# A change to a kernel

A Trainium2 kernel in Tile for eight cores. Each change is traced through the code before it is run; then its result is given, and at the end why.

## The inputs

From the reference program:

~~~python
D_MODEL = 1024
BATCH = 1
SEQ = 512
DEPTH = 1
EXPAND = 2
D_MIX = EXPAND * D_MODEL
HEAD_DIM = 64
D_SSM = D_MIX // 2
D_ATT = D_MIX - D_SSM
H_SSM = D_SSM // HEAD_DIM
H_ATT = D_ATT // HEAD_DIM
SSM_GROUPS = 2
SSM_HPG = H_SSM // SSM_GROUPS
D_STATE = 128
CONV_K = 4
CONV_DIM = D_SSM + 2 * SSM_GROUPS * D_STATE
SSD_CHUNK = 128
DT_MIN = 0.001
DT_MAX = 0.1
ATT_BLOCK = 128
N_EXPERT_GROUPS = 4
EXPERTS_PER_GROUP = 8
N_EXPERTS = N_EXPERT_GROUPS * EXPERTS_PER_GROUP
D_EXPERT = D_MODEL // 4
TOP_K_IN_GROUP = 2
EPS = 1e-6
OFF_Z = 0
OFF_XBC = OFF_Z + D_SSM
OFF_DT = OFF_XBC + CONV_DIM
OFF_Q = OFF_DT + H_SSM
OFF_K = OFF_Q + D_ATT
OFF_V = OFF_K + D_ATT
OFF_F = OFF_V + D_ATT
IN_COLS = OFF_F + H_ATT
kernel_name = "hybrid_ssd_fox_hmoe"
_drawn_inputs = setup_float32
def setup_float32(seed: int = 0) -> dict:
    key = jax.random.key(0)
    ks = jax.random.split(key, 24)
    f32 = jnp.float32
    nrm = lambda k, shp, sc: (jax.random.normal(k, shp, f32) * sc).astype(f32)
    gain = lambda k, shp: 1.0 + 0.05 * jax.random.normal(k, shp, f32)
    dt0 = jnp.exp(jax.random.uniform(ks[5], (DEPTH, H_SSM), f32, np.log(DT_MIN), np.log(DT_MAX)))
    return {
        "x": jax.random.normal(ks[0], (BATCH, SEQ, D_MODEL), f32),
        "norm_mix_w": gain(ks[1], (DEPTH, D_MODEL)),
        "w_in": nrm(ks[2], (DEPTH, D_MODEL, IN_COLS), D_MODEL ** -0.5),
        "conv_w": nrm(ks[3], (DEPTH, CONV_K, CONV_DIM), CONV_K ** -0.5),
        "conv_b": nrm(ks[4], (DEPTH, CONV_DIM), 0.01),
        "dt_bias": dt0 + jnp.log(-jnp.expm1(-dt0)),
        "a_log": jnp.log(jax.random.uniform(ks[6], (DEPTH, H_SSM), f32, 1.0, 16.0)),
        "d_skip": gain(ks[7], (DEPTH, H_SSM)),
        "ssm_norm_w": gain(ks[8], (DEPTH, D_SSM)),
        "q_norm_w": gain(ks[9], (DEPTH, HEAD_DIM)),
        "k_norm_w": gain(ks[10], (DEPTH, HEAD_DIM)),
        "fox_f_bias": 3.0 + 0.5 * jax.random.normal(ks[11], (DEPTH, H_ATT), f32),
        "att_out_norm_w": gain(ks[12], (DEPTH, D_ATT)),
        "w_out": nrm(ks[13], (DEPTH, D_MIX, D_MODEL), D_MIX ** -0.5),
        "norm_ffn_w": gain(ks[14], (DEPTH, D_MODEL)),
        "w_router_group": nrm(ks[15], (DEPTH, D_MODEL, N_EXPERT_GROUPS), D_MODEL ** -0.5),
        "b_router_group": nrm(ks[16], (DEPTH, N_EXPERT_GROUPS), 0.01),
        "w_router_expert": nrm(ks[17], (DEPTH, D_MODEL, N_EXPERTS), D_MODEL ** -0.5),
        "b_router_expert": nrm(ks[18], (DEPTH, N_EXPERTS), 0.01),
        "w_expert_gate": nrm(ks[19], (DEPTH, N_EXPERTS, D_MODEL, D_EXPERT), D_MODEL ** -0.5),
        "w_expert_up": nrm(ks[20], (DEPTH, N_EXPERTS, D_MODEL, D_EXPERT), D_MODEL ** -0.5),
        "w_expert_down": nrm(ks[21], (DEPTH, N_EXPERTS, D_EXPERT, D_MODEL), D_EXPERT ** -0.5),
    }
def setup_float32(seed=0):
    import zlib
    import numpy as np
    out = dict(_drawn_inputs(seed))
    spreads = {}
    factors = {'conv_b': 4.764, 'b_router_group': 7.827, 'b_router_expert': 6.448}
    for name, (base, spread) in spreads.items():
        noise = np.random.default_rng([zlib.crc32(name.encode()), seed]).standard_normal(out[name].shape)
        drawn = base * np.exp(spread * noise) if base else spread * noise
        out[name] = __import__('jax').numpy.asarray(drawn.astype(out[name].dtype))
    for name, factor in factors.items():
        out[name] = (out[name] * factor).astype(out[name].dtype)
    return out
def setup_inputs():
    return {k: jnp.asarray(v).astype(jnp.bfloat16) for k, v in setup_float32(0).items()}
~~~

## The kernel

This version passes the check below. Parts that the changes do not touch are left out, as marked.

~~~python
from concourse import mybir
import concourse.bass as bass
from concourse.masks import make_identity, make_block_diagonal
C8 = ("core_a", "core_b", "hbm")
A = mybir.AluOpType
F = mybir.ActivationFunctionType
AX = mybir.AxisListType
bf = mybir.dt.bfloat16
f32 = mybir.dt.float32
i32 = mybir.dt.int32
EPS = 1e-6
NEG = -1e30
SLOTS = 64
def input_shard_spec():
    return {}
def kernel(tc, ins, outs):
    nc = tc.nc
    V, S, G, PE, SP = nc.vector, nc.scalar, nc.gpsimd, nc.tensor, nc.sync
    G8 = [list(range(8))]
    with (
        tc.sbuf_pool(name="sb", bufs=1) as pool,
        tc.sbuf_pool(name="wk", bufs=2) as wk,
        tc.psum_pool(name="ps", bufs=7) as pp,
        tc.manual_schedule(engines={mybir.EngineType.PE, mybir.EngineType.Activation, mybir.EngineType.DVE,
                                    mybir.EngineType.SP}),
    ):
        def T(shape, dt, name):
            return pool.tile(shape, dt, name=name, tag=name)
        def W(shape, dt, tag):
            return wk.tile(shape, dt, name=tag, tag=tag)
        def PS():
            return pp.tile([128, 512], f32, name="ps", tag="ps")
        def PSB():
            return pp.tile([128, 1024], bf, name="psb", tag="ps")
        prA = T([8, 128], bf, "prA")
        SP.dma_start(out=prA[:], in_=ins["norm_mix_w"][0].rearrange("(k c) -> k c", c=128))
        xall = pool.tile([128, 4, 1024], bf, name="xall", tag="bigA")
        for b in range(4):
            SP.dma_start(out=xall[:, b, :], in_=ins["x"][0, b * 128:(b + 1) * 128, :])
        S.preload_act_table_set("natural_log_exp_and_others")
        ident = T([128, 128], bf, "ident")
        make_identity(nc, ident[:])
        ones = T([128, 128], bf, "ones")
        V.memset(ones[:], 1.0)
        half = T([128, 512], bf, "half")
        V.memset(half[:], 0.5)
        pid = SP.partition_id()
        pidg = G.partition_id()
        pida = S.partition_id()
        pidv = V.partition_id()
        pidp = PE.partition_id()
        hp = T([128, 4, 2], bf, "hp")
        for j, nm in enumerate(("dt_bias", "a_log", "fox_f_bias", "d_skip")):
            S.dma_start(out=hp[:, j, :], in_=ins[nm][0:1, bass.ds(pida * 2, 2)].to_broadcast([128, 2]))
        Wi = ins["w_in"][0].rearrange("(k p) c -> p k c", p=128)
        wbig = pool.tile([128, 4, 8, 128], bf, name="wbig", tag="bigC")
        wqk = T([128, 2, 8, 128], bf, "wqk")
        wvd = T([128, 8, 132], bf, "wvd")
        def load_block(t, off, grp=False):
            o = ((pid // 4) * 128 + off) if grp else (pid * 128 + off)
            SP.dma_start(out=t, in_=Wi[:, :, bass.ds(o, 128)])
            return t
        wq = load_block(wqk[:, 0], 2576)
        wkk = load_block(wqk[:, 1], 3600)
        load_block(wvd[:, :, 0:128], 4624)
        SP.dma_start(out=wvd[:, :, 128:130], in_=Wi[:, :, bass.ds(pid * 2 + 2560, 2)])
        SP.dma_start(out=wvd[:, :, 130:132], in_=Wi[:, :, bass.ds(pid * 2 + 5648, 2)])
        wB = load_block(wbig[:, 1], 2048, grp=True)
        wC = load_block(wbig[:, 2], 2304, grp=True)
        wx = load_block(wbig[:, 0], 1024)
        wz = load_block(wbig[:, 3], 0)
        pr = T([64, 128], bf, "pr")
        V.memset(pr[:], 0.0)
        pr2 = T([24, 128], bf, "pr2")
        for j, nm in enumerate(("ssm_norm_w", "att_out_norm_w", "norm_ffn_w")):
            SP.dma_start(out=pr2[8 * j:8 * j + 8, :], in_=ins[nm][0].rearrange("(k c) -> k c", c=128))
        goff = (pidg // 4) * 128
        offs_c = [pidg * 128, goff + 1024, goff + 1280]
        for j, nm in enumerate(("q_norm_w", "k_norm_w")):
            G.dma_start(out=pr[36 + j:37 + j, :].rearrange("p (r c) -> p r c", r=2),
                        in_=ins[nm][0:1, :].unsqueeze(1).to_broadcast([1, 2, 64]))
        for j in range(3):
            G.dma_start(out=pr[24 + 4 * j:28 + 4 * j, :], in_=ins["conv_w"][0][:, bass.ds(offs_c[j], 128)])
        for j in range(3):
            G.dma_start(out=pr[40 + j:41 + j, :], in_=ins["conv_b"][0:1, bass.ds(offs_c[j], 128)])
        Wo = ins["w_out"][0].rearrange("(k p) c -> p k c", p=128)
        woS = T([128, 8, 1024], bf, "woS")
# ... lines 88 to 90 left out
        for dh in range(2):
            SP.dma_start(out=xres[dh * 64:(dh + 1) * 64, :],
                         in_=ins["x"][0][bass.ds(pid * 64, 64), dh * 512:(dh + 1) * 512])
        nfw = T([128, 512], bf, "nfw")
        for dh in range(2):
            SP.dma_start(out=nfw[dh * 64:(dh + 1) * 64, :],
                         in_=ins["norm_ffn_w"][0:1, dh * 512:(dh + 1) * 512].to_broadcast([64, 512]))
        xs = pool.tile([128, 3, 128], bf, name="xs", tag="yw0")
        rec = T([128, 8, 3, 128], bf, "rec")
        eps = T([128, 2], f32, "eps")
        V.memset(eps[:, 0:1], EPS)
        V.memset(eps[:, 1:2], 4 * EPS)
        dps = pp.tile([128, 512], f32, name="dps", tag="dummy", bufs=1)
        def warm(n):
            for _ in range(n):
                PE.matmul(dps[:], ones[:], half[:], start=True, stop=True)
        warm(4)
        ptp = PSB()
        PE.transpose(ptp[:, 0:8], prA[:], ident[0:8, 0:8])
        pcA = T([128, 8], f32, "pcA")
        V.tensor_copy(pcA[:], ptp[:, 0:8])
        hTa = pool.tile([128, 6, 515], bf, name="hTa", tag="bigB")
# ... lines 113 to 115 left out
        def hTk(k, sl=slice(0, 512)):
            sl = slice(sl.start + 3, sl.stop + 3) if isinstance(sl, slice) else sl
            return hTa[:, k, sl] if k < 6 else hTb[:, k - 6, sl]
        rs = T([128, 4], f32, "rs")
        ssq = T([128, 4], f32, "ssq")
        def sqx(b):
            junk = W([128, 1024], bf, "junk")
            S.activation(junk[:], xall[:, b, :], F.Square, accum_out=ssq[:, b:b + 1])
        sqx(0)
        for b in range(4):
            tp = PSB()
            for k in range(8):
                PE.transpose(tp[:, k * 128:(k + 1) * 128], xall[:, b, k * 128:(k + 1) * 128], ident[:])
# ... lines 129 to 146 left out
        U = T([128, 128], bf, "U")
        G.affine_select(out=U[:], in_=ones[:], compare_op=A.is_ge, fill=0.0, base=0,
                        pattern=[[1, 128]], channel_multiplier=-1)
        SU = T([128, 128], bf, "SU")
        G.affine_select(out=SU[:], in_=ones[:], compare_op=A.is_gt, fill=0.0, base=0,
                        pattern=[[1, 128]], channel_multiplier=-1)
        SL = T([128, 128], bf, "SL")
        G.affine_select(out=SL[:], in_=ones[:], compare_op=A.is_gt, fill=0.0, base=0,
                        pattern=[[-1, 128]], channel_multiplier=1)
# ... lines 156 to 165 left out
        def proj(w):
            ps = PS()
            for k in range(8):
                PE.matmul(ps[:], w[:, k, :], hTk(k), start=(k == 0), stop=(k == 7))
            return ps
# ... lines 171 to 177 left out
        def sqr(ps):
            sq = W([128, 512], bf, "sq")
            S.activation(sq[:], ps[:], F.Square)
            return sq
# ... lines 182 to 201 left out
        for i in range(2):
            V.tensor_tensor(dtv[:, 2 * i:2 * i + 2],
                            pv[i][:, 0:264].rearrange("p (b c) -> p b c", b=2)[:, :, 128:132]
                            .rearrange("p b (j h) -> p b j h", j=2),
                            rs[:, 2 * i:2 * i + 2].unsqueeze(2).unsqueeze(3).to_broadcast([128, 2, 2, 2]), A.mult)
        V.tensor_tensor(dtf[:], dtf[:], hpf[:, 0:4:2, :].unsqueeze(2).to_broadcast([128, 2, 4, 2]), A.add)
        nab = T([128, 2, 4, 2], f32, "nab")
        V.scalar_tensor_tensor(nab[:], dtf[:], -1.0, dtf[:], A.mult, A.min)
# ... lines 210 to 216 left out
        for j in range(3):
            for k in range(4):
                (V if j else G).tensor_scalar(diag[:, j, k, :], ident[:], pc[:, 24 + 4 * j + k:25 + 4 * j + k], 0.5, A.mult, A.mult)
        for b in range(4):
            o = pv[b // 2][:, (b % 2) * 132:(b % 2) * 132 + 132]
            S.activation(va[:, b, :, 0:64], o[:, 0:128].rearrange("p (h d) -> p h d", h=2), F.Copy,
                         scale=rs[:, b:b + 1])
        def ssum(sq):
            ss = PS()
            PE.matmul(ss[:], bones[:], sq[:], start=True, stop=False, skip_group_check=True)
            for b in range(4):
                PE.matmul(ss[:, b * 128:(b + 1) * 128], rme[:, b:b + 1].to_broadcast([128, 128]), ident[:],
                          start=False, stop=True, skip_group_check=True)
            return ss
        ssq_ = ssum(sqq)
# ... lines 232 to 235 left out
        rB = rBp[:, 3:515]
        qa = [T([128, 512], bf, f"qa{h}") for h in range(2)]
        ka = [T([128, 512], bf, f"ka{h}") for h in range(2)]
        for h in range(2):
            G.memset(qa[h][64:96, :], 1.0)
        def rsq(ss):
            rq = W([128, 512], f32, "lq")
            S.activation(rq[:], ss[:], F.Ln, scale=1.0 / 64)
            S.activation(rq[:], rq[:], F.Exp, scale=-0.5)
            return rq
        def qkn(ps, rq, dst, wcol):
            for h in range(2):
                s64 = slice(h * 64, (h + 1) * 64)
                V.scalar_tensor_tensor(dst[h][0:64, :], ps[s64, :], wcol[s64, :], rq[s64, :], A.mult, A.mult)
        XT = T([128, 512], bf, "XT")
        def conv_a(w):
            ps = proj(w)
            u = W([128, 515], bf, "u")
            G.memset(u[:, 0:3], 0.0)
            V.tensor_tensor(u[:, 3:515], ps[:], rB, A.mult)
            return u
        psbc = PS()
        toff = (pidp % 4) * 128
        for j, w in enumerate((wB, wC)):
            for k in range(8):
                PE.matmul(psbc[:, j * 131:(j + 1) * 131], w[:, k, :], hTk(k, bass.ds(toff, 131)),
                          start=(k == 0), stop=(k == 7))
        ubc = T([128, 2, 131], bf, "ubc")
        V.tensor_tensor(ubc[:], psbc[:, 0:262].rearrange("p (j t) -> p j t", j=2),
                        rBp[:, bass.ds((pidv % 4) * 128, 131)].unsqueeze(1).to_broadcast([128, 2, 131]), A.mult)
        nA = T([128, 2], f32, "nA")
        S.activation(nA[:], hpf[:, 1, :], F.Exp)
# ... lines 268 to 274 left out
        spl = T([128, 2, 4, 2], f32, "spl")
        V.scalar_tensor_tensor(spl[:, 0], dtf[:, 0], 0.0, l1[:, 0], A.max, A.add)
        V.scalar_tensor_tensor(spl[:, 1], dtf[:, 1], 0.0, l1[:, 1], A.min, A.subtract)
        dt = spl[:, 0]
        al = T([128, 2, 4, 2], f32, "al")
        V.scalar_tensor_tensor(al[:, 0], spl[:, 0], -1.0, nA[:].unsqueeze(1).to_broadcast([128, 4, 2]), A.mult, A.mult)
        V.tensor_scalar(al[:, 1], spl[:, 1], -1.0, None, A.mult)
        alh = T([128, 2, 4, 2], bf, "alh")
# ... lines 283 to 286 left out
        for h in range(2):
            for i, hl in enumerate((alh, all_)):
                t = T([128, 4, 128], bf, f"aU{h}{i}")
                G.tensor_tensor(t[:], U[:].unsqueeze(1).to_broadcast([128, 4, 128]),
                                hl[:, 0, :, h:h + 1].to_broadcast([128, 4, 128]), A.mult)
                aU[h, i] = t[:].rearrange("p b l -> p (b l)")
        def qkn1(ps, rq, dst, wcol, h):
            s64 = slice(h * 64, (h + 1) * 64)
            V.scalar_tensor_tensor(dst[h][0:64, :], ps[s64, :], wcol[s64, :], rq[s64, :], A.mult, A.mult)
        kw = pc[:, 37:38]
        qkn1(psq, rqq, qa, qw[:], 0)
        ux = conv_a(wx)
        cps = PS()
        n = 0
        for hl in (alh, all_):
            src = hl[:, 1].rearrange("p b h -> p (b h)")
            for (m, j) in [(U, 0), (ones, 1), (ones, 2), (ones, 3)]:
                PE.matmul(cps[:, 2 * j:8], m[:], src[:, 0:8 - 2 * j], start=(n == 0), stop=(n == 7),
                          skip_group_check=True)
                n += 1
        sps = PS()
        for (j, m) in ((0, U), (1, SL), (2, ones)):
            for hl in (alh, all_):
                PE.matmul(sps[:, 8 * j:8 * j + 8], m[:], hl[:, 0].rearrange("p b h -> p (b h)"),
                          start=(hl is alh), stop=(hl is all_))
        kc = T([128, 4, 2, 32], bf, "kc")
        G.memset(kc[:], 0.0)
        G.memset(kc[:, :, :, 2:4], 1.0)
        cv = cps[:, 0:8].rearrange("p (b h) -> p b h", b=4)
        V.tensor_copy(kc[:, :, :, 0], cv)
        V.tensor_tensor(kc[:, :, :, 1], cv, kc[:, :, :, 0], A.subtract)
        esc = T([128, 3, 4, 2], f32, "esc")
        S.activation(esc[:].rearrange("p a b h -> p (a b h)"), sps[:, 0:24], F.Exp)
        cbc_ = PS()
        for j in range(2):
            for k in range(4):
                PE.matmul(cbc_[:, j * 128:(j + 1) * 128], diag[:, j + 1, k, :], ubc[:, j, k:k + 128],
                          start=(k == 0), stop=(k == 3))
        cp2 = PS()
        for k in range(4):
            PE.matmul(cp2[:], diag[:, 0, k, :], ux[:, k:k + 512], start=(k == 0), stop=(k == 3))
        thb = T([128, 2, 128], bf, "thb")
        BTc = T([128, 128], bf, "BTc")
        for j in range(2):
            S.activation(thb[:, j, :], cbc_[:, j * 128:(j + 1) * 128], F.Tanh, bias=cbh[:, j + 1:j + 2])
        S.activation(thb[:], thb[:], F.Copy, bias=1.0)
        thx_ = W([128, 512], bf, "th")
        S.activation(thx_[:], cp2[:], F.Tanh, bias=cbh[:, 0:1])
        S.activation(thx_[:], thx_[:], F.Copy, bias=1.0)
        qkn1(psq, rqq, qa, qw[:], 1)
        ws = T([128, 4, 2], f32, "ws")
        V.tensor_tensor(ws[:], esc[:, 1], dt, A.mult)
        qkn1(psk, rqk, ka, kw, 0)
        for j, dst in enumerate((BTc[:], xs[:, 2, :])):
            V.scalar_tensor_tensor(dst, cbc_[:, j * 128:(j + 1) * 128], cbh[:, j + 1:j + 2], thb[:, j, :],
                                   A.add, A.mult)
        qkn1(psk, rqk, ka, kw, 1)
        dec, ecum = {}, {}
        def segs_pe(h):
            seg, cbc = PS(), PS()
            for (o, m) in ((seg, SL), (cbc, ones)):
                for i in range(2):
                    PE.matmul(o[:], m[:], aU[h, i], start=(i == 0), stop=(i == 1))
            return seg, cbc
        def segs_act(h, sc):
            for (o, dct, nm) in ((sc[0], dec, "dec"), (sc[1], ecum, "ecum")):
                d = T([128, 512], bf, f"{nm}{h}")
                S.activation(d[:], o[:], F.Exp)
                dct[h] = d
        sc0 = segs_pe(0)
        cbp = PS()
        PE.matmul(cbp[:, 0:128], BTc[:], xs[:, 2, :], start=True, stop=True)
        btp = PSB()
        PE.transpose(btp[:, 0:128], BTc[:], ident[:])
        S.copy(xs[:, 1, :], btp[:, 0:128])
        ktp = PSB()
        for b in range(4):
            PE.transpose(ktp[0:64, b * 128:(b + 1) * 128], kc[:, b].rearrange("p h c -> p (h c)"), ident[:])
        S.copy(ka[0][64:96, :], ktp[0:32, 0:512])
        V.tensor_tensor(xs[:, 0, :], cbp[:, 0:128], U[:], A.mult)
        with tc.collective(replica_groups=G8, shared_outs=[rec[:]], sems=1) as cc:
            inc = cc.remote_dma_broadcast_einops(rec[:], xs[:], remote_sem=cc.sems[0], repeat="R p a c -> S p R a c")
            cc.wait_inc(cc.sems[0], inc, acquire=[rec[:]])
        woA = [pool.tile([128, 4, 1024], bf, name=f"woA{i}", tag=f"woA{i}") for i in range(2)]
        for i in range(2):
# ... lines 372 to 377 left out
        br = T([64, 36], bf, "br")
        SP.dma_start(out=br[:, 0:4], in_=ins["b_router_group"][0:1, :].to_broadcast([64, 4]))
        SP.dma_start(out=br[:, 4:36], in_=ins["b_router_expert"][0:1, :].to_broadcast([64, 32]))
        wg = T([128, 4, 8, 256], bf, "wg")
        wu = T([128, 4, 8, 256], bf, "wu")
        def wexp(nm, e):
            return ins[nm][0][bass.ds(pid * 4 + e, 1)]
        def load_gu(t, nm, e):
            SP.dma_start(out=t[:, e], in_=wexp(nm, e).rearrange("o (k p) c -> p (o k) c", p=128))
        V.scalar_tensor_tensor(XT[:], cp2[:], cbh[:, 0:1], thx_[:], A.add, A.mult)
        V.tensor_copy(ka[1][64:96, :], ktp[32:64, 0:512])
        segs_act(0, sc0)
        sc1 = segs_pe(1)
        segs_act(1, sc1)
        mx = T([128, 4, 2], f32, "mx")
        def pass1(b):
            for h in range(2):
                n = (b + 1) * 128
                ps = PS()
                PE.matmul(ps[:, 0:n], qa[h][0:66, b * 128:(b + 1) * 128], ka[h][0:66, 0:n], start=True, stop=False)
                PE.matmul(ps[:, n - 128:n], ident[:], mq[:], start=False, stop=True)
                V.tensor_reduce(mx[:, b, h:h + 1], ps[:, 0:n], AX.X, A.max)
        pass1(3)
        pass1(2)
        xtp = PSB()
        for c in range(4):
            PE.transpose(xtp[:, c * 128:(c + 1) * 128], XT[:, c * 128:(c + 1) * 128], ident[:])
        Xn = T([128, 8, 64], bf, "Xn")
        S.copy(Xn[:].rearrange("p c d -> p (c d)"), xtp[:, 0:512])
        Xd = T([128, 8, 64], bf, "Xd")
        G.tensor_tensor(Xd[:], Xn[:], dt.rearrange("p b h -> p (b h)").unsqueeze(2).to_broadcast([128, 8, 64]), A.mult)
        psz = PS()
        for k in range(4):
            PE.matmul(psz[:], wz[:, k, :], hTk(k), start=(k == 0), stop=False, skip_group_check=True)
        pass1(1)
        pass1(0)
        qc = T([128, 4, 2, 32], bf, "qc")
        G.memset(qc[:], 0.0)
        G.memset(qc[:, :, :, 0:2], 1.0)
        V.tensor_scalar(qc[:, :, :, 2], mx[:], -1.0, None, A.mult)
        V.scalar_tensor_tensor(qc[:, :, :, 3], mx[:], -1.0, qc[:, :, :, 2], A.mult, A.subtract)
        Xw = T([128, 8, 64], bf, "Xw")
        V.tensor_tensor(Xw[:], xtp[:, 0:512].rearrange("p (c d) -> p c d", c=8),
                        ws[:].rearrange("p b h -> p (b h)").unsqueeze(2).to_broadcast([128, 8, 64]), A.mult)
        for k in range(4, 8):
            PE.matmul(psz[:], wz[:, k, :], hTk(k), start=False, stop=(k == 7), skip_group_check=True)
        qtp = [PSB(), PSB()]
        for h in range(2):
            for b in range(4):
                PE.transpose(qtp[h][0:32, b * 128:(b + 1) * 128], qc[:, b, h, :], ident[:])
        S.copy(qa[0][64:96, :], qtp[0][0:32, 0:512])
        V.tensor_copy(qa[1][64:96, :], qtp[1][0:32, 0:512])
        stp = PS()
        gp4 = (pidp // 4) * 4
        for c in range(3):
            PE.matmul(stp[:, c * 128:(c + 1) * 128], rec[:, bass.ds(gp4 + c, 1), 1, :].rearrange("p o n -> p (o n)"),
                      Xw[:, 2 * c:2 * c + 2, :].rearrange("p h d -> p (h d)"), start=True, stop=True)
        zs = W([128, 512], bf, "sq")
        V.tensor_tensor(zs[:], psz[:], rB, A.mult)
        PT = {}
        def pass2(kt):
            for h in range(2):
                n = 512 - 128 * kt
                ps = PS()
                PE.matmul(ps[:, 0:n], ka[h][0:68, kt * 128:(kt + 1) * 128], qa[h][0:68, kt * 128:512],
                          start=True, stop=False)
                PE.matmul(ps[:, 0:128], ident[:], mk[:], start=False, stop=True)
                p = T([128, n], bf, f"PT{kt}{h}")
                S.activation(p[:], ps[:, 0:n], F.Exp)
                PT[kt, h] = p
        thz = W([128, 512], bf, "th")
        S.activation(thz[:], zs[:], F.Tanh, scale=0.5)
        pass2(0)
        hf = T([128, 3, 2, 64], f32, "hf")
        hin = T([128, 3, 2, 64], bf, "hin")
        sv = stp[:, 0:384].rearrange("p (c h d) -> p c h d", c=3, h=2)
        V.tensor_copy(hf[:, 0], sv[:, 0])
        for c in (1, 2):
            for h in range(2):
                V.scalar_tensor_tensor(hf[:, c, h, :], hf[:, c - 1, h, :], esc[:, 2, c, h:h + 1], sv[:, c, h, :],
                                       A.mult, A.add)
        M, Cp = {}, {}
        def mul_rec(nm, h, i, by, G_):
            t = T([128, 512], bf, f"{nm}{h}")
            eng, pe_ = (G, pidg) if G_ else (V, pidv)
            eng.tensor_tensor(t[:].rearrange("p (c l) -> p c l", c=4), rec[:, bass.ds((pe_ // 4) * 4, 4), i, :],
                              by[h][:].rearrange("p (c l) -> p c l", c=4), A.mult)
            return t
        Cp[0] = mul_rec("Cp", 0, 2, ecum, True)
        M[1] = mul_rec("M", 1, 0, dec, True)
        Cp[1] = mul_rec("Cp", 1, 2, ecum, True)
        G.tensor_copy(hin[:], hf[:])
        M[0] = mul_rec("M", 0, 0, dec, False)
        z2 = T([128, 512], bf, "z2")
        V.scalar_tensor_tensor(z2[:], thz[:], 1.0, zs[:], A.add, A.mult)
        pass2(1)
        pass2(2)
        pass2(3)
        ptp3 = PSB()
        PE.transpose(ptp3[:, 0:24], pr2[:], ident[0:24, 0:24])
        pc2 = T([128, 24], f32, "pc2")
        V.tensor_copy(pc2[:], ptp3[:, 0:24])
        dsk = T([128, 128], bf, "dsk")
        for h in range(2):
            s64 = slice(h * 64, (h + 1) * 64)
            G.tensor_scalar(dsk[s64, :], ident[s64, :], hpf[s64, 3, h:h + 1], None, A.mult)
        J = T([128, 128], f32, "J")
        for i in range(2):
            for j in range(2):
                G.tensor_copy(J[i * 64:(i + 1) * 64, j * 64:(j + 1) * 64],
                              ident[i * 64:(i + 1) * 64, i * 64:(i + 1) * 64])
        yA = T([128, 8, 64], bf, "yA")
        yS = T([128, 8, 64], bf, "yS")
        yr2 = T([128, 2, 8, 64], bf, "yr2")
        yrS, yrA = yr2[:, 0], yr2[:, 1]
        yp = PS()
        PE.matmul(yp[:], dsk[:], XT[:], start=True, stop=False, skip_group_check=True)
        for c in range(4):
            sl = slice(c * 128, (c + 1) * 128)
            for h in range(2):
                hs = slice(h * 64, (h + 1) * 64)
                PE.matmul(yp[hs, sl], Xd[:, 2 * c + h, :], M[h][:, sl], start=False, stop=(c == 0),
                          skip_group_check=True)
                if c:
                    PE.matmul(yp[hs, sl], hin[:, c - 1, h, :], Cp[h][:, sl], start=False, stop=True,
                              skip_group_check=True)
        V.tensor_tensor(yS[:].rearrange("p s t -> p (s t)"), yp[:], z2[:], A.mult)
        def att_tail():
            on = T([128, 4, 2, 64], bf, "on")
            ovv = []
            for h in range(2):
                ov = PS()
                for b in range(4):
                    for kt in range(b + 1):
                        PE.matmul(ov[:, b * 65:b * 65 + 65], PT[kt, h][:, (b - kt) * 128:(b - kt + 1) * 128],
# ... lines 513 to 517 left out
            for h in range(2):
                V.tensor_tensor(on[:, :, h, :], ovv[h][:, :, 0:64],
                                rc[:, h].unsqueeze(2).to_broadcast([128, 4, 64]), A.mult)
            warm(2)
            otp = PSB()
            for b in range(4):
                PE.transpose(otp[:, b * 128:(b + 1) * 128], on[:, b].rearrange("p h d -> p (h d)"), ident[:])
            S.copy(yA[:].rearrange("p s t -> p (s t)"), otp[:, 0:512])
        sqp = PS()
# ... lines 527 to 530 left out
        def mix_in(s, yr):
            ysq = T([128, 8, 64], bf, f"ysq{s}")
            S.activation(ysq[:].rearrange("p r t -> p (r t)"), yr.rearrange("p r t -> p (r t)"), F.Square)
            yw = T([128, 8, 64], bf, f"yw{s}")
            for i in range(2):
                r4 = slice(4 * i, 4 * i + 4)
                V.tensor_tensor(yw[:, r4], yr[:, r4],
                                pc2[:, 8 * s + 4 * i:8 * s + 4 * i + 4].unsqueeze(2).to_broadcast([128, 4, 64]), A.mult)
            return ysq, yw
        def mix(s, ysq, yw):
            for r in range(8):
                for dh in range(2):
                    PE.matmul(acc[s][dh * 64:(dh + 1) * 64, :], yw[:, r, :],
                              (woA[r // 4][:, r % 4] if s else woS[:, r])[:, dh * 512:(dh + 1) * 512], start=(r == 0), stop=(r == 7))
                if r == (3 if s else 7):
                    for dh in range(2):
                        for r2 in range(8):
                            PE.matmul(sqp[dh * 64:(dh + 1) * 64, s:s + 1], ysq[:, r2, :], ones[:, 0:1],
                                      start=(r2 == 0), stop=(r2 == 7))
        def mix_rs(s):
            S.activation(lny[:, s:s + 1], sqp[:, s:s + 1], F.Ln, scale=1.0 / 1024, bias=eps[:, 1 - s:2 - s])
            S.activation(yrs[:, s:s + 1], lny[:, s:s + 1], F.Exp, scale=-0.5)
        x1a = T([128, 512], f32, "x1a")
        x1 = T([128, 512], f32, "x1")
        with tc.collective(replica_groups=G8, shared_outs=[yr2[:]], sems=2) as cc:
            for i, (src, dst) in enumerate(((yS, yrS), (yA, yrA))):
                if i:
                    att_tail()
# ... lines 559 to 563 left out
                if i:
                    load_gu(wg, "w_expert_gate", 1)
                    load_gu(wu, "w_expert_up", 1)
                    load_gu(wg, "w_expert_gate", 2)
                inc = cc.remote_dma_broadcast_einops(
                    dst, src[:], remote_sem=cc.sems[i], rearrange="R p S f -> S p R f")
                cc.wait_inc(cc.sems[i], inc, acquire=[dst])
            warm(1)
            mi0 = mix_in(0, yrS)
# ... lines 573 to 575 left out
            wdc = T([128, 2, 2, 1024], bf, "wdc")
            def load_wd(dst, e):
                SP.dma_start(out=dst, in_=wexp("w_expert_down", e).rearrange("o (k p) c -> p (o k) c", p=128))
            def wdt(e, ft):
                return (wdc[:, e - 1, ft, :] if e in (1, 2) else wdd[:, ft, :] if e else (wdb if ft else wda)[:])
            wrf = T([128, 8, 36], f32, "wrf")
            V.tensor_tensor(wrf[:], wr[:], pc2[:, 16:24].unsqueeze(2).to_broadcast([128, 8, 36]), A.mult)
            brf = T([64, 36], f32, "brf")
            V.tensor_copy(brf[:], br[:])
            mix_rs(0)
            V.scalar_tensor_tensor(x1a[:], acc[0][:], yrs[:, 0:1], xres[:], A.mult, A.add)
            mix(1, *mi1)
            warm(2)
            mix_rs(1)
            for i in range(2):
                cs = slice(i * 256, (i + 1) * 256)
                V.scalar_tensor_tensor(x1[:, cs], acc[1][:, cs], yrs[:, 1:2], x1a[:, cs], A.mult, A.add)
        junk2 = T([128, 512], bf, "junk2")
        fsq = T([128, 2], f32, "fsq")
        x1tp = [PS(), PS()]
        x1T = pool.tile([128, 4, 128], f32, name="x1T", tag="wqk")
# ... lines 597 to 600 left out
        def logits(j2):
            for j in (2 * j2, 2 * j2 + 1):
                for dh in range(2):
                    PE.matmul(lps[0:64, 0:36], x1T[:, j, dh * 64:(dh + 1) * 64], wrf[:, dh * 4 + j, :],
                              start=(j == 0 and dh == 0), stop=(j == 3 and dh == 1))
# ... lines 606 to 624 left out
        hall = pool.tile([128, 4, 2, 512], bf, name="hall", tag="bigA")
        mall = T([128, 4, 32], bf, "mall")
        gall = T([128, 4, 32], bf, "gall")
        with tc.collective(replica_groups=G8, shared_outs=[hall[:], mall[:], gall[:]], sems=4) as cc:
            def send_tok(dst, src, i):
                inc = cc.remote_dma_broadcast_einops(
                    dst, src, remote_sem=cc.sems[i],
                    repeat="R (b a) c -> S (R a) b c", sizes={"b": 4, "a": 16})
                cc.wait_inc(cc.sems[i], inc, acquire=[dst])
            send_tok(hall[:, :, 0, :], h2b[0:64, :], 0)
            lg = T([64, 36], f32, "lg")
# ... lines 636 to 661 left out
            gtb = pool.tile([64, 2048], bf, name="gtb", tag="wqk")
# ... lines 663 to 665 left out
            wdd = pool.tile([128, 2, 1024], bf, name="wdd", tag="wqk")
            V.tensor_copy(wu[0:1, 2, 0, 0:2], gtb[0:1, 0:2])
            wda = pool.tile([128, 1024], bf, name="wda", tag="yr2")
# ... lines 669 to 695 left out
        gah = T([128, 4, 4], bf, "gah")
        V.tensor_copy(gah[:], gall[:, :, bass.ds(pidv * 4, 4)])
        def ohp(b, p):
            return oh[:, p, b].rearrange("p e j -> p (e j)")
# ... lines 700 to 703 left out
        xg = pool.tile([128, 2, 8, 128], bf, name="xg", tag="bigC")
        for p in range(2):
            for d4 in range(2):
                ps = PS()
                for i in range(4):
                    dd_ = d4 * 4 + i
                    for b in range(4):
                        PE.matmul(ps[:, i * 128:(i + 1) * 128],
                                  hall[:, b].rearrange("p h c -> p (h c)")[:, dd_ * 128:(dd_ + 1) * 128],
                                  ohp(b, p), start=(b == 0), stop=(b == 3))
                dst = xg[:, p, d4 * 4:d4 * 4 + 4, :].rearrange("p a t -> p (a t)")
                if d4 == 0:
                    V.tensor_copy(dst, ps[:])
                else:
                    S.copy(dst, ps[:])
        hid = T([128, 4, 2, 64], bf, "hid")
        ye = T([128, 2, 2, 2, 256], bf, "ye")
        gs = T([128, 2], f32, "gs")
        ohT = T([128, 2, 512], bf, "ohT")
        def gate_up(p):
            gp = PS()
            up = PS()
            for (dst, w) in ((gp, wg), (up, wu)):
                for i in range(2):
                    e = 2 * p + i
                    for ft in range(2):
                        c0 = (i * 2 + ft) * 64
                        for k in range(8):
                            PE.matmul(dst[:, c0:c0 + 64], w[:, e, k, ft * 128:(ft + 1) * 128],
                                      xg[:, p, k, i * 64:(i + 1) * 64], start=(k == 0), stop=(k == 7))
            th2 = W([128, 256], bf, "th")
            S.activation(th2[:], gp[:, 0:256], F.Tanh, scale=0.5)
            sg = W([128, 256], f32, "sq")
            V.scalar_tensor_tensor(sg[:], th2[:], 1.0, gp[:, 0:256], A.add, A.mult)
            V.tensor_tensor(hid[:, 2 * p:2 * p + 2].rearrange("p e f t -> p (e f t)"), sg[:], up[:, 0:256], A.mult)
        def slot_info():
            gsl = PS()
            for p in range(2):
                for b in range(4):
                    PE.matmul(gsl[:, p * 4:p * 4 + 4], ohp(b, p), gah[:, b, :], start=(b == 0), stop=(b == 3))
            for p in range(2):
                for i in range(2):
                    V.tensor_scalar(gs[i * 64:(i + 1) * 64, p:p + 1],
                                    gsl[i * 64:(i + 1) * 64, p * 4 + 2 * p + i:p * 4 + 2 * p + i + 1],
                                    0.5, None, A.mult)
            for p in range(2):
                tp = PSB()
                for b in range(4):
                    PE.transpose(tp[:, b * 128:(b + 1) * 128], ohp(b, p), ident[:])
                V.tensor_copy(ohT[:, p, :], tp[:, 0:512])
        def down(p, pc_):
            yps = PS()
            for ft in range(2):
                for i in range(2):
                    e = 2 * p + i
                    PE.matmul(yps[i * 64:(i + 1) * 64, :], hid[:, e, ft, :],
                              wdt(e, ft).rearrange("p (h q c) -> p q h c", h=2, q=2)[:, pc_],
                              start=(ft == 0), stop=(ft == 1))
            dst = ye[:, p, pc_].rearrange("p h c -> p (h c)")
            if pc_ == 0:
                S.activation(dst, yps[:], F.Copy, scale=gs[:, p:p + 1])
            else:
                V.tensor_scalar(dst, yps[:], gs[:, p:p + 1], None, A.mult)
        def overflow():
            mf = mall[:].rearrange("p b e -> p (b e)")
            pps2 = PS()
            for n, (m, j) in enumerate([(U, 0), (ones, 1), (ones, 2), (ones, 3)]):
                PE.matmul(pps2[:, 32 * j:128], m[:], mf[:, 0:128 - 32 * j], start=(n == 0), stop=(n == 3),
                          skip_group_check=True)
            og = pool.tile([128, 4, 32], bf, name="og", tag="yw0")
            V.scalar_tensor_tensor(og[:].rearrange("p b e -> p (b e)"), pps2[:, 0:128], float(SLOTS),
                                   gall[:].rearrange("p b e -> p (b e)"), A.is_gt, A.mult)
            ogd = nc.dram_tensor("ogd", [128, 4, 32], bf)
            SP.dma_start(out=ogd[:, :, :], in_=og[:])
            ogm = pool.tile([64, 32], bf, name="ogm", tag="yw1")
            for b in range(4):
                SP.dma_start(out=ogm[b * 16:(b + 1) * 16, :], in_=ogd[bass.ds(pid * 16, 16), b, :])
            ogf = pool.tile([64, 32], f32, name="ogf", tag="ysq0")
            V.tensor_scalar(ogf[:], ogm[:], 0.5, None, A.mult)
            h2t = pool.tile([128, 4, 128], bf, name="h2t", tag="ysq1")
            tp = PSB()
            for j in range(4):
                PE.transpose(tp[:, j * 128:(j + 1) * 128], h2b[:, j * 128:(j + 1) * 128], ident[:])
            V.tensor_copy(h2t[:].rearrange("p j t -> p (j t)"), tp[:, 0:512])
            big = pool.tile([128, 8, 1024], bf, name="big", tag="woS")
            wgx = big[:, 0:2, :].rearrange("p a (k c) -> p (a k) c", c=256)
            wux = big[:, 2:4, :].rearrange("p a (k c) -> p (a k) c", c=256)
            wdx = big[:, 4:6, :]
            hx = big[0:64, 6, 0:256]
            hxt = big[:, 7, 0:128].rearrange("p (f t) -> p f t", f=2)
            thx = pool.tile([64, 256], f32, name="thx", tag="M0")
            with tc.For_i(0, 32) as e:
                for (t, nm) in ((wgx, "w_expert_gate"), (wux, "w_expert_up"), (wdx, "w_expert_down")):
                    SP.dma_start(out=t, in_=ins[nm][0][bass.ds(e, 1)].rearrange("o (k p) c -> p (o k) c", p=128))
                gp, up = PS(), PS()
                for (dst, w) in ((gp, wgx), (up, wux)):
                    for k in range(8):
                        PE.matmul(dst[0:64, 0:256], h2t[:, k % 4, (k // 4) * 64:(k // 4) * 64 + 64], w[:, k, :],
                                  start=(k == 0), stop=(k == 7))
                S.activation(thx[:], gp[0:64, 0:256], F.Tanh, scale=0.5)
                V.scalar_tensor_tensor(thx[:], thx[:], 1.0, gp[0:64, 0:256], A.add, A.mult)
                V.scalar_tensor_tensor(hx, thx[:], ogf[:, bass.ds(e, 1)], up[0:64, 0:256], A.mult, A.mult)
                tph = PSB()
                for f in range(2):
                    PE.transpose(tph[:, f * 64:(f + 1) * 64], hx[:, f * 128:(f + 1) * 128], ident[0:64, 0:64])
                V.tensor_copy(hxt, tph[:, 0:128].rearrange("p (f t) -> p f t", f=2))
                yo = PS()
                for f in range(2):
                    for dh in range(2):
                        PE.matmul(yo[dh * 64:(dh + 1) * 64, :], hxt[:, f, :], wdx[:, f, dh * 512:(dh + 1) * 512],
                                  start=(f == 0), stop=(f == 1))
                V.tensor_tensor(x1[:], x1[:], yo[:], A.add)
        part = pool.tile([128, 2, 4, 2, 256], bf, name="part", tag="bigC")
        pr_in = pool.tile([128, 2, 8, 256], bf, name="pr_in", tag="bigB")
        fo = T([128, 2, 256], bf, "fo")
        fin = pool.tile([128, 2, 8, 256], bf, name="fin", tag="bigA")
        over = nc.values_load(flag[0:1, 0:1], min_val=0, max_val=1)
        gate_up(0)
        with tc.If(over > 0):
            overflow()
        slot_info()
        gate_up(1)
        down(0, 0)
        down(0, 1)
        down(1, 0)
        down(1, 1)
        with tc.collective(replica_groups=G8, shared_outs=[pr_in[:], fin[:]], sems=6) as cc:
            def combine(q):
                for b in range(4):
                    ps = PS()
                    for p in range(2):
                        PE.matmul(ps[:], ohT[:, p, b * 128:(b + 1) * 128],
                                  ye[:, p, q].rearrange("p h c -> p (h c)"), start=(p == 0), stop=(p == 1))
                    dst = part[:, q, b].rearrange("p h c -> p (h c)")
                    if b % 2 == 0:
                        V.tensor_copy(dst, ps[:])
                    else:
                        S.copy(dst, ps[:])
                for dh in range(2):
                    dst = pr_in[dh * 64:(dh + 1) * 64, q]
                    inc = cc.remote_dma_broadcast_einops(
                        dst, part[:, q, :, dh, :], remote_sem=cc.sems[2 * q + dh],
                        rearrange="R (S a) b c -> S (b a) R c")
                    cc.wait_inc(cc.sems[2 * q + dh], inc, acquire=[dst])
            combine(0)
            combine(1)
            ov = outs[0][0].rearrange("(r t) (h q c) -> h q t r c", r=8, h=2, q=2)
            for q in range(2):
                fps = PS()
                if q == 0:
                    warm(3)
                for r in range(8):
                    PE.matmul(fps[:, 0:256], ident[:], pr_in[:, q, r, :], start=(r == 0), stop=(r == 7))
                V.tensor_tensor(fo[:, q], fps[:, 0:256], x1[:, q * 256:(q + 1) * 256], A.add)
                inc = cc.remote_dma_broadcast_einops(fin[:, q], fo[:, q], remote_sem=cc.sems[4 + q],
                                                     repeat="R p c -> S p R c")
                cc.wait_inc(cc.sems[4 + q], inc, acquire=[fin[:, q]])
                for dh in range(2):
                    (SP if dh == 0 else S).dma_start(out=ov[dh, q], in_=fin[dh * 64:(dh + 1) * 64, q])
~~~

## The check

Each version is built for the chip and then run in the instruction-level simulator with its race detector on. The run must end, and the outputs must be finite and agree with the reference within bounds. A version can fail by a data race, a semaphore race, a deadlock, NaN or inf, wrong values, a read of memory that it has not written, or a refusal by the build. The simulator fills memory that was never written with NaN and refuses most reads of bytes that still belong to an earlier tile. Tile gives a tile its slot at its first write; tiles of one tag take their slots in the order in which the code first writes them, while other ready work may be reordered; a deadlock over slots is found when the kernel is built.

## Change 1, to the kernel above

~~~diff
--- before.py
+++ after.py
@@ -1,5 +1,6 @@
 from concourse import mybir
 import concourse.bass as bass
+from concourse.libnrt import CoreAddress, get_dma_mask_from_physical, logical_to_physical_core_id
 from concourse.masks import make_identity, make_block_diagonal
 C8 = ("core_a", "core_b", "hbm")
 A = mybir.AluOpType
@@ -325,6 +326,10 @@
         cp2 = PS()
         for k in range(4):
             PE.matmul(cp2[:], diag[:, 0, k, :], ux[:, k:k + 512], start=(k == 0), stop=(k == 3))
+        ptp3 = PSB()
+        PE.transpose(ptp3[:, 0:24], pr2[:], ident[0:24, 0:24])
+        pc2 = T([128, 24], f32, "pc2")
+        V.tensor_copy(pc2[:], ptp3[:, 0:24])
         thb = T([128, 2, 128], bf, "thb")
         BTc = T([128, 128], bf, "BTc")
         for j in range(2):
@@ -416,9 +421,6 @@
         G.memset(qc[:, :, :, 0:2], 1.0)
         V.tensor_scalar(qc[:, :, :, 2], mx[:], -1.0, None, A.mult)
         V.scalar_tensor_tensor(qc[:, :, :, 3], mx[:], -1.0, qc[:, :, :, 2], A.mult, A.subtract)
-        Xw = T([128, 8, 64], bf, "Xw")
-        V.tensor_tensor(Xw[:], xtp[:, 0:512].rearrange("p (c d) -> p c d", c=8),
-                        ws[:].rearrange("p b h -> p (b h)").unsqueeze(2).to_broadcast([128, 8, 64]), A.mult)
         for k in range(4, 8):
             PE.matmul(psz[:], wz[:, k, :], hTk(k), start=False, stop=(k == 7), skip_group_check=True)
         qtp = [PSB(), PSB()]
@@ -426,14 +428,12 @@
             for b in range(4):
                 PE.transpose(qtp[h][0:32, b * 128:(b + 1) * 128], qc[:, b, h, :], ident[:])
         S.copy(qa[0][64:96, :], qtp[0][0:32, 0:512])
-        V.tensor_copy(qa[1][64:96, :], qtp[1][0:32, 0:512])
-        stp = PS()
-        gp4 = (pidp // 4) * 4
-        for c in range(3):
-            PE.matmul(stp[:, c * 128:(c + 1) * 128], rec[:, bass.ds(gp4 + c, 1), 1, :].rearrange("p o n -> p (o n)"),
-                      Xw[:, 2 * c:2 * c + 2, :].rearrange("p h d -> p (h d)"), start=True, stop=True)
         zs = W([128, 512], bf, "sq")
         V.tensor_tensor(zs[:], psz[:], rB, A.mult)
+        V.tensor_copy(qa[1][64:96, :], qtp[1][0:32, 0:512])
+        Xw = T([128, 8, 64], bf, "Xw")
+        V.tensor_tensor(Xw[:], xtp[:, 0:512].rearrange("p (c d) -> p c d", c=8),
+                        ws[:].rearrange("p b h -> p (b h)").unsqueeze(2).to_broadcast([128, 8, 64]), A.mult)
         PT = {}
         def pass2(kt):
             for h in range(2):
@@ -448,14 +448,11 @@
         thz = W([128, 512], bf, "th")
         S.activation(thz[:], zs[:], F.Tanh, scale=0.5)
         pass2(0)
-        hf = T([128, 3, 2, 64], f32, "hf")
-        hin = T([128, 3, 2, 64], bf, "hin")
-        sv = stp[:, 0:384].rearrange("p (c h d) -> p c h d", c=3, h=2)
-        V.tensor_copy(hf[:, 0], sv[:, 0])
-        for c in (1, 2):
-            for h in range(2):
-                V.scalar_tensor_tensor(hf[:, c, h, :], hf[:, c - 1, h, :], esc[:, 2, c, h:h + 1], sv[:, c, h, :],
-                                       A.mult, A.add)
+        stp = PS()
+        gp4 = (pidp // 4) * 4
+        for c in range(3):
+            PE.matmul(stp[:, c * 128:(c + 1) * 128], rec[:, bass.ds(gp4 + c, 1), 1, :].rearrange("p o n -> p (o n)"),
+                      Xw[:, 2 * c:2 * c + 2, :].rearrange("p h d -> p (h d)"), start=True, stop=True)
         M, Cp = {}, {}
         def mul_rec(nm, h, i, by, G_):
             t = T([128, 512], bf, f"{nm}{h}")
@@ -466,17 +463,23 @@
         Cp[0] = mul_rec("Cp", 0, 2, ecum, True)
         M[1] = mul_rec("M", 1, 0, dec, True)
         Cp[1] = mul_rec("Cp", 1, 2, ecum, True)
-        G.tensor_copy(hin[:], hf[:])
         M[0] = mul_rec("M", 0, 0, dec, False)
+        hf = T([128, 2, 64], f32, "hf")
+        hin = T([128, 3, 2, 64], bf, "hin")
+        hf0 = T([128, 2, 64], f32, "hf0")
+        sv = stp[:, 0:384].rearrange("p (c h d) -> p c h d", c=3, h=2)
+        V.tensor_copy(hf0[:], sv[:, 0])
+        for h in range(2):
+            V.scalar_tensor_tensor(hf[:, h, :], hf0[:, h, :], esc[:, 2, 1, h:h + 1], sv[:, 1, h, :], A.mult, A.add)
+        for h in range(2):
+            V.scalar_tensor_tensor(hin[:, 2, h, :], hf[:, h, :], esc[:, 2, 2, h:h + 1], sv[:, 2, h, :], A.mult, A.add)
+        G.tensor_copy(hin[:, 0], hf0[:])
+        G.tensor_copy(hin[:, 1], hf[:])
         z2 = T([128, 512], bf, "z2")
         V.scalar_tensor_tensor(z2[:], thz[:], 1.0, zs[:], A.add, A.mult)
         pass2(1)
         pass2(2)
         pass2(3)
-        ptp3 = PSB()
-        PE.transpose(ptp3[:, 0:24], pr2[:], ident[0:24, 0:24])
-        pc2 = T([128, 24], f32, "pc2")
-        V.tensor_copy(pc2[:], ptp3[:, 0:24])
         dsk = T([128, 128], bf, "dsk")
         for h in range(2):
             s64 = slice(h * 64, (h + 1) * 64)
@@ -818,9 +821,9 @@
         fo = T([128, 2, 256], bf, "fo")
         fin = pool.tile([128, 2, 8, 256], bf, name="fin", tag="bigA")
         over = nc.values_load(flag[0:1, 0:1], min_val=0, max_val=1)
-        gate_up(0)
         with tc.If(over > 0):
             overflow()
+        gate_up(0)
         slot_info()
         gate_up(1)
         down(0, 0)
@@ -855,8 +858,14 @@
                 for r in range(8):
                     PE.matmul(fps[:, 0:256], ident[:], pr_in[:, q, r, :], start=(r == 0), stop=(r == 7))
                 V.tensor_tensor(fo[:, q], fps[:, 0:256], x1[:, q * 256:(q + 1) * 256], A.add)
-                inc = cc.remote_dma_broadcast_einops(fin[:, q], fo[:, q], remote_sem=cc.sems[4 + q],
-                                                     repeat="R p c -> S p R c")
-                cc.wait_inc(cc.sems[4 + q], inc, acquire=[fin[:, q]])
+                for arm in tc.SwitchCoreId([mybir.EngineType.Pool]):
+                    me = arm.logical % 8
+                    phys = [logical_to_physical_core_id(arm.logical - me + r, arm.node_id_4) for r in range(8)]
+                    masks = [get_dma_mask_from_physical(p, phys[0]) for p in phys]
+                    dst = CoreAddress.from_physical(phys[0])
+                    cc.remote_dma(fin[:, q, me], fo[:, q], remote_sem=cc.sems[4 + q], pid=dst.pnc,
+                                  routing_id=arm.pa.rid, dma_engine_mask=masks[me])
+                    if me == 0:
+                        cc.wait_inc(cc.sems[4 + q], sum(m.bit_count() for m in masks), acquire=[fin[:, q]])
                 for dh in range(2):
                     (SP if dh == 0 else S).dma_start(out=ov[dh, q], in_=fin[dh * 64:(dh + 1) * 64, q])
~~~

### Trace

1. Hunks in order.
 - (a) An import of `CoreAddress`, `get_dma_mask_from_physical`, `logical_to_physical_core_id`.
 - (b) `ptp3` (tag `ps`), its transpose of `pr2`, and `pc2` move up behind `cp2`.
 - (c) `Xw` moves behind the `qtp` copies.
 - (d) `stp` moves behind `pass2(0)`, and `zs` now precedes the `qa[1]` copy.
 - (e) `hf` shrinks to [128,2,64], `hf0` is new, and `hin[:, 2]` is written by the Vector engine. The block now follows `M[0]`.
 - (f) The old `ptp3` block goes.
 - (g) `gate_up(0)` moves behind the `If`.
 - (h) The last broadcast of `fo` into `fin` becomes a per-core `cc.remote_dma`, with `wait_inc` only in one arm.

2. Hunk (b), operands. `pr2` is filled by three loads of 8 rows each: `pr2[8 * j:8 * j + 8, :]`, j = 0, 1, 2, rows 0 to 23. The transpose reads all 24 rows and `ident[0:24, 0:24]`, and writes bf16 columns 0 to 23. The loads are issued long before, and `pc2` is first read in `mix_in` or `wrf`. Who writes `pc2` before that? `V.tensor_copy(pc2[:], ptp3[:, 0:24])`, now earlier. Closed.

3. Hunk (b), slots. Tag `ps` has 7 slots. Can the extra tile at this place make a cycle? Live at `ptp3`: `psq` and `psk` (later `qkn1` calls read them), `cbc_`, and `cp2` (read by `XT` after the first collective). `cps` and `sps` have their last readers above, in `V.tensor_tensor(kc[:, :, :, 1], cv` and the `esc` activation. With `ptp3` that is five. Its only reader is the next Vector line and depends on nothing later. The following PE tiles are seg, cbc, `cbp`, `btp`, `ktp`. With `cp2` they make six live, while `psq`, `psk` and `cbc_` are released by Vector lines standing before `segs_pe(0)`. None of these lines needs seg or `ktp`. No cycle.

4. Hunk (c). `Xw` reads `xtp` and `ws`; it is now below `V.tensor_copy(qa[1][64:96, :], ...)`. So `xtp` lives alongside `psz`, `qtp[0]`, `qtp[1]`: four slots. The pass1 tiles before them are freed by their own `V.tensor_reduce`, earlier on the same queue. `pass2(0)` takes two more, six in all. Vector order: `qc` writes, `zs` (needs `psz`, whose k = 4..7 matmuls precede the `qtp` transposes), the `qa[1]` copy, `Xw`. None needs `pass2`. The Scalar order is the `qa[0]` copy, `thz`, then the Exps; `thz` waits for `zs`, which waits only for `psz`. Closed.

5. Hunk (d). `stp` matmuls for c = 0, 1, 2 read `Xw[:, 2 * c:2 * c + 2, :]` and `rec[..., 1, :]`. `Xw` is written by the Vector line above and `rec` by the first collective. Each c starts its own columns, 128c to 128c+127, with `start=True`; each is a single matmul, so a cleared bank bit costs no partial sum. `stp` lives until the `hf` lines; `M[0]` precedes them on the Vector queue and needs only `rec` and `dec[0]`. Does `pass2(1)` on the PE block it? Its slots are freed by Scalar Exps, which do not need `stp`. Closed.

6. Hunk (e), values. Before: hf0 = s0, hf1 = hf0·e1 + s1, hf2 = hf1·e2 + s2, then a copy to bf16. After: `hf0` = sv[:,0]; `hf` uses `esc[:, 2, 1, h:h + 1]` and `sv[:, 1]`; `hin[:, 2]` uses `esc[:, 2, 2, h:h + 1]`, `hf` and `sv[:, 2]`. Both h are written before any h of the next stage. `hin[:, 0]` is copied from `hf0` and `hin[:, 1]` from `hf`, on GpSimd, SBUF to SBUF, which is legal. One PSUM tensor per Vector instruction respects the PSUM page of the Trainium skill. Readers use `hin[:, c - 1, h, :]`, c = 1, 2, 3, giving 0, 1, 2: all written. The numbers agree.

7. Hunk (g). Does `overflow()` destroy something that `gate_up(0)` now reads later? It allocates `big` over `woS`, `og`/`ogm` over `yw0`/`yw1`, `ogf`/`h2t` over `ysq0`/`ysq1`, `thx` over `M0`. `gate_up(0)` reads `wg`, `wu`, `xg` (`bigC`), and writes `th`/`sq` tiles and `hid`. None shares those tags. `overflow()` reads neither `hid` nor `gp` of the main path. The move is harmless.

8. Hunk (h), addressing. For each arm `me = arm.logical % 8`; `phys` lists the group's eight cores; `dst = CoreAddress.from_physical(phys[0])`. Trip me = 0 sends `fo[:, q]`, [128,256], into `fin[:, q, 0]` of core 0. Trip me = 3 sends into `fin[:, q, 3]` of core 0. Trip me = 7 sends into `fin[:, q, 7]` of core 0. Slots on core 0 are disjoint and all eight are filled for q = 0 and 1. The destination core never depends on `me`.

9. Hunk (h), the wait. Core 0 waits for `sum(m.bit_count() for m in masks)` on `cc.sems[4 + q]`. Each sender uses `dma_engine_mask=masks[me]`, the same function of the same pair, so the total names all eight arrivals. Separate semaphores serve q = 0 and 1, so no increment of one meets the other's wait. Core 0's read is covered by the acquire, provided that the switch joins before the later DMA, which Tile's dependency on `fin[:, q]` supplies. Core 0 receives what it needs.

10. Hunk (h), the other cores. Who writes `fin` on core 3? Formerly the broadcast with `repeat="R p c -> S p R c"` reached every core. Now the only writer of any `fin` byte is `cc.remote_dma(fin[:, q, me], ...)`, and it lands on `phys[0]`. Core 3's own `fin` gets nothing, and with `if me == 0:` it waits for nothing.

11. Is the read on core 3 removed as well? The lines `for dh in range(2):` and `(SP if dh == 0 else S).dma_start(out=ov[dh, q], in_=fin[dh * 64:(dh + 1) * 64, q])` stand outside the arm loop, so every core executes them. On core 3 they read 64 partitions × 8 × 256 elements of `fin`. `fin` lies in tag `bigA`, whose earlier tiles are `xall` and `hall`. `hall` is [128,4,2,512], 8192 bytes per partition; `fin` is [128,2,8,256], also 8192 bytes. So the bytes on cores 1 to 7 still hold `hall`. The simulator refuses most reads of bytes that still belong to an earlier tile.

12. Could something else claim those bytes? `shared_outs=[pr_in[:], fin[:]]` declares the tile for remote writing, but no printed line stores anything there on cores 1 to 7. If the claim alone were enough for the simulator, cores 1 to 7 would store stale `hall` rows as their output, which is harmless only where core 0's output alone is compared. That case remains the way to a pass.

13. Weighing. Hunks (a) to (g) keep values, slots and order. The fault is in (h): seven cores read `fin` that nobody writes there, on every schedule. Wrong outputs on those cores would be the later form of the same fault. The forecast is a refused read of another tile's data by the final output DMA on a core other than 0.

Verdict before the run: it reads memory that it has not written, or goes out of bounds (chance of passing: 27 in 100).

### Result

The version read memory that it had not written, or went out of bounds.

~~~text
concourse.bass_interp.WorkerFailure: Worker process crashed during simulation: 2 (exit code 1), 3 (exit code 1), 4 (exit code 1), 5 (exit code 1), 6 (exit code 1), 7 (exit code 1), 8 (exit code 1)
Worker 2 raised RuntimeError: Attempt to read data for sbuf tensor fin_1105 (id: 172) accessed memory that's potentially conflicting with
- hall_946 (line 628, id: 140)
(The other workers' errors are in this exception's `raised`, and on stderr.)
~~~

## Trying a fix

Steps 10 and 11 found it: workers 2 to 8 are cores 1 to 7, and `fin_1105` there still overlies `hall_946`. A repair can keep the output read of `fin` off those cores; placing it beside the one `wait_inc` preserves the gather on core 0.

~~~diff
--- before.py
+++ after.py
@@ -868,4 +868,4 @@
                     if me == 0:
                         cc.wait_inc(cc.sems[4 + q], sum(m.bit_count() for m in masks), acquire=[fin[:, q]])
-                for dh in range(2):
-                    (SP if dh == 0 else S).dma_start(out=ov[dh, q], in_=fin[dh * 64:(dh + 1) * 64, q])
+                        for dh in range(2):
+                            G.dma_start(out=ov[dh, q], in_=fin[dh * 64:(dh + 1) * 64, q])
~~~

Only core 0 now reads `fin`, and a dependent inside its arm waits for that arm's count. The Pool engine, the one named in the switch, issues both stores. All eight sends for q = 0 are independent of core 0's q = 1 send, so waiting there closes no cycle. The main risk is that the check compares the outputs of cores 1 to 7, which stay unwritten; a smaller one is a refusal of DMAs inside the arm. Chance of passing: 70 in 100.

The patched version passed the check.

The pass confirms that removing the read of `fin` on cores 1 to 7 is enough; it does not show which cores' outputs are compared. The patch cures the fault, but those cores now store no output. Both stores leave SP and Activation for Pool, where core 0's q = 1 send comes behind the wait for q = 0. Naming SP and Activation in the switch, so that they could issue the stores inside the arm, is an alternative that was not tried. The patched version was not run on a chip.

## Why change 1 failed

The rule is the checker's: most reads of bytes still owned by an earlier tile are refused, and this output DMA's is one of them. Before the change, the `repeat="R p c -> S p R c"` broadcast wrote `fin` on all eight cores, and every core's `wait_inc` covered its output read.

On a chip the read would be legal and return old `hall` rows on seven cores. Core 0 gets its eight pieces either way. Whether that harms depends on whether only core 0's output is used; the patched version's pass suggests so, likely.

The trace in hindsight. Steps 10 and 11 decided it, and both hold, as does the size that step 11 gives (4·2·512·2 = 2·8·256·2 = 8192 bytes).

Step 12's doubt, whether `shared_outs` alone would satisfy the simulator, is settled: it does not. Its other doubt, whether seven cores with a wrong output matter, is likely answered by the pass of the patched version, whose cores 1 to 7 store nothing. Step 13's "Wrong outputs on those cores would be the later form of the same fault" is thus likely not a failure of this check.

Step 9 leans on Tile joining the arms before the output DMA; a dependent after the join does wait for the largest count announced. The join pads that count in the arms that announce less, so on cores 1 to 7 the read waits for no arrival, and step 10 holds in effect.

To carry over. When a broadcast to all cores becomes a send to one core, check that every core which still reads its own copy of the destination has something that writes it, local or remote, or else keep that read to the receiving core's arm; a declared shared output is not a write.
